# A change to a kernel

A Trainium2 kernel in raw Bass. Each change is traced through the code before it is run; then its result is given, and at the end why.

## The inputs

From the reference program:

~~~python
D_MODEL = 1024
BATCH = 1
SEQ = 512
DEPTH = 1
D_FF = 2816
POOL_WIDTH = D_MODEL // 2
POOL_WINDOWS = (2, 4, 8, 16)
N_POOL_GROUPS = len(POOL_WINDOWS)
POOL_GROUP = POOL_WIDTH // N_POOL_GROUPS
HEAD_DIM = 64
N_HEADS = D_MODEL // HEAD_DIM
N_KV_HEADS = N_HEADS // 8
GQA_GROUP = N_HEADS // N_KV_HEADS
WINDOW = 128
BLOCK = 128
ATTN_WIDTH = N_HEADS * HEAD_DIM
KV_WIDTH = N_KV_HEADS * HEAD_DIM
N_BRANCHES = 2
IN_WIDTH = POOL_WIDTH + ATTN_WIDTH + 2 * KV_WIDTH + N_BRANCHES * D_MODEL
RMS_EPS = 1e-6
kernel_name = "hybrid_pool_swa_sink_macaron_layer"
_drawn_inputs = setup_inputs
def setup_inputs(seed: int = 0) -> dict:
    key = jax.random.key(seed)
    ks = jax.random.split(key, 24)
    f32 = jnp.float32
    def nrm(k, shape, fan_in):
        return jax.random.normal(k, shape, f32) * (fan_in ** -0.5)
    def gain(k, shape):
        return jnp.ones(shape, f32) + 0.02 * jax.random.normal(k, shape, f32)
    return {
        "x": jax.random.normal(ks[0], (BATCH, SEQ, D_MODEL), f32),
        "ffn1_norm": gain(ks[1], (D_MODEL,)),
        "ffn1_w_gate": nrm(ks[2], (D_MODEL, D_FF), D_MODEL),
        "ffn1_w_up": nrm(ks[3], (D_MODEL, D_FF), D_MODEL),
        "ffn1_w_down": nrm(ks[4], (D_FF, D_MODEL), D_FF),
        "mix_norm": gain(ks[5], (D_MODEL,)),
        "w_in": nrm(ks[6], (D_MODEL, IN_WIDTH), D_MODEL),
        "pool_w": nrm(ks[7], (N_POOL_GROUPS, POOL_GROUP, POOL_GROUP), POOL_GROUP),
        "pool_scale": gain(ks[8], (POOL_WIDTH,)),
        "w_pool_out": nrm(ks[9], (POOL_WIDTH, D_MODEL), POOL_WIDTH),
        "q_norm": gain(ks[10], (HEAD_DIM,)),
        "k_norm": gain(ks[11], (HEAD_DIM,)),
        "sinks": 0.5 * jax.random.normal(ks[12], (N_HEADS,), f32),
        "w_attn_out": nrm(ks[13], (ATTN_WIDTH, D_MODEL), ATTN_WIDTH),
        "gate_bias": 0.01 * jax.random.normal(ks[14], (N_BRANCHES * D_MODEL,), f32),
        "w_out": nrm(ks[15], (D_MODEL, D_MODEL), D_MODEL),
        "ffn2_norm": gain(ks[16], (D_MODEL,)),
        "ffn2_w_gate": nrm(ks[17], (D_MODEL, D_FF), D_MODEL),
        "ffn2_w_up": nrm(ks[18], (D_MODEL, D_FF), D_MODEL),
        "ffn2_w_down": nrm(ks[19], (D_FF, D_MODEL), D_FF),
    }
def setup_inputs(seed=0):
    import zlib
    import numpy as np
    out = dict(_drawn_inputs(seed))
    spreads = {}
    factors = {'ffn1_norm': 6.111,
     'mix_norm': 5.659,
     'pool_scale': 20.523,
     'q_norm': 45.022,
     'k_norm': 45.226,
     'sinks': 200.0,
     'gate_bias': 33.041,
     'ffn2_norm': 24.849}
    for name, (base, spread) in spreads.items():
        noise = np.random.default_rng([zlib.crc32(name.encode()), seed]).standard_normal(out[name].shape)
        drawn = base * np.exp(spread * noise) if base else spread * noise
        out[name] = __import__('jax').numpy.asarray(drawn.astype(out[name].dtype))
    for name, factor in factors.items():
        out[name] = (out[name] * factor).astype(out[name].dtype)
    return out
~~~

## The kernel

This version passes the check below. Parts that the changes do not touch are left out, as marked.

~~~python
from contextlib import ExitStack
import numpy as np
import concourse.bass as bass
from concourse import mybir
F32 = mybir.dt.float32
F32R = mybir.dt.float32r
ALU = mybir.AluOpType
ACT = mybir.ActivationFunctionType
P = 128
TOK = 512
D = 1024
DT = D // P
FF = 2816
FT = FF // P
POOL_WINDOWS = (2, 4, 8, 16)
PG = len(POOL_WINDOWS)
PAD = max(POOL_WINDOWS)
HD = 64
KV = 2
QT = 8
BLK = 128
NB = TOK // BLK
EPS = 1e-6
MASKED = -1e30
SLOTS = 4
TILES = 8
UNIT = TILES * P
HALF = DT // 2
DOWN = FT * HALF // TILES
U_GU1 = 0
U_DN1 = U_GU1 + 2 * FT
U_POOL = U_DN1 + 2 * DOWN
# ... lines 33 to 35 left out
U_PO = U_Q + QT
U_GATE = U_PO + PG
U_AO = U_GATE + 2 * DT
# ... lines 39 to 41 left out
UNITS = U_DN2 + 2 * DOWN
C_ONES, C_ID, C_HEADS, C_MASK, C_INV = 0, 128, 256, 384, 640
CONSTS = C_INV + PG * PAD
P_N1, P_MIX, P_N2, P_PSC, P_QN, P_KN, P_BIAS, P_SINK = 0, 8, 16, 24, 28, 29, 30, 46
PARAMS = 62
def layer_kernel(nc, x_in, consts_in, params_in, poolw_in, weights_in, out):
    ctx = ExitStack()
    with ctx:
        def sb(name, shape, dt=F32, at=ctx):
            return at.enter_context(nc.sbuf_tensor(name, shape, dt))
        def sem(name):
            return ctx.enter_context(nc.semaphore(name))
        h = sb("h", [P, DT, TOK])
        raw = sb("w_raw", [P, SLOTS, UNIT])
        high = sb("w_high", [P, SLOTS, UNIT], F32R)
        low = sb("w_low", [P, SLOTS, UNIT], F32R)
        consts = sb("consts", [P, CONSTS])
        params = sb("params", [P, PARAMS])
        half_bias = sb("half_bias", [P, 2 * DT])
        rinv = sb("rinv", [P, TOK])
        sq = sb("squares", [P, 2, TOK])
        gt = sq
        acc = sb("sum_of_squares", [P, TOK])
# ... lines 65 to 68 left out
        with ExitStack() as u_scope:
            uh = sb("u_high", [P, DT, TOK], F32R, u_scope)
            ul = sb("u_low", [P, DT, TOK], F32R, u_scope)
            with ExitStack() as s:
                ffn1 = dict(
                    hid_h=sb("hid1_high", [P, FT, TOK], F32R, s), hid_l=sb("hid1_low", [P, FT, TOK], F32R, s),
                    gate=sb("gate1", [P, 2, TOK], F32, s), tanh=sb("tanh1", [P, 2, TOK], F32, s),
                    up=sb("up1", [P, 2, TOK], F32, s))
            with ExitStack() as s:
                pb = sb("pool_branch", [P, DT, TOK], F32, s)
# ... lines 79 to 86 left out
                kn = sb("k_normed", [P, BLK + TOK], F32, s)
                vtok = sb("v_tokens", [P, 1 + NB, P], F32, s)
                rq = sb("rq", [P, NB * QT * KV], F32, s)
                qtmp = sb("rq_tmp", [P, 3, NB * QT * KV], F32, s)
                with ExitStack() as t:
                    q = sb("q", [P, QT, TOK], F32, t)
                with ExitStack() as t:
                    oh = sb("attn_high", [P, QT, TOK], F32R, t)
# ... lines 95 to 97 left out
                    ol = sb("attn_low", [P, QT, TOK], F32R, t)
                    with ExitStack() as v:
                        mix_h = sb("mixed_high", [P, PG, TOK], F32R, v)
                        mix_l = sb("mixed_low", [P, PG, TOK], F32R, v)
                        xp = sb("pool_in", [P, PAD + TOK], F32, v)
# ... lines 103 to 117 stand in the diff
                        smx = sb("score_max", [P, 2, 4], F32, v)
                        nmax = sb("neg_max", [P, 2, 4], F32, v)
                        rows = sb("row_sums", [P, 2, 4], F32, v)
                        esink = sb("exp_sink", [P, 2, 4], F32, v)
# ... lines 122 to 128 left out
        with ExitStack() as s:
            ffn2 = dict(
                hid_h=sb("hid2_high", [P, FT, TOK], F32R, s), hid_l=sb("hid2_low", [P, FT, TOK], F32R, s),
                gate=sb("gate2", [P, 2, TOK], F32, s), tanh=sb("tanh2", [P, 2, TOK], F32, s),
                up=sb("up2", [P, 2, TOK], F32, s))
            uh2 = sb("u2_high", [P, DT, TOK], F32R, s)
# ... lines 135 to 144 stand in the diff
        pw_high = sem("pw_high")
        pw_low = sem("pw_low")
        h_ready = [None] + [sem(f"h_ready{n}") for n in (1, 2)]
        u_high = [sem(f"u_high_done{n}") for n in range(3)]
        u_low = [sem(f"u_low_done{n}") for n in range(3)]
# ... lines 150 to 171 left out
        k_ready = sem("k_ready")
        v_scaled = sem("v_scaled")
        v_turned = sem("v_turned")
        v_ready = sem("v_ready")
        q_ready = sem("q_ready")
        q_squared = sem("q_squared")
        q_summed = sem("q_summed")
        q_var = sem("q_var")
        q_root = sem("q_root")
        rq_ready = sem("rq_ready")
        pb_ready = sem("pb_ready")
        q_block_high = sem("q_block_high_done")
        q_block_low = sem("q_block_low_done")
        k_block_high = sem("k_block_high_done")
        k_block_low = sem("k_block_low_done")
        v_block_high = sem("v_block_high_done")
        v_block_low = sem("v_block_low_done")
        rq_now_ready = sem("rq_now_ready")
        scored = sem("scored")
        mask_set = sem("mask_set")
        masked = sem("masked")
# ... lines 193 to 195 left out
        exp_done = sem("exp_done")
# ... lines 197 to 202 left out
        weighed = sem("weighed")
        attn_high = sem("attn_high_done")
        attn_low = sem("attn_low_done")
        gate_scaled = sem("gate_scaled")
# ... lines 207 to 211 left out
        merged_low = sem("merged_low_done")
        final_ready = sem("final_ready")
# ... lines 214 to 239 stand in the diff
                sp.dma_start(out[:, c, :], h[:, c, :]).then_inc(stored, 16)
            sp.wait_ge(stored, 16 * DT)
        @block.tensor
        def _(pe):
            def passes(bank, s, tile, xh, xl, start, stop):
                wh = high[:, s, tile * P:(tile + 1) * P]
                wl = low[:, s, tile * P:(tile + 1) * P]
                o = psum[:, bank, :]
# ... lines 248 to 281 stand in the diff
                        xl = F["hid_l"][:, bass.ds(2 * c2 + kk, 1), :].rearrange("p a t -> p (a t)")
                        mm = passes(HALF * half + m, s, 2 * m + kk, xh, xl,
                                    start and kk == 0, stop and kk == 1)
                    if stop and m < HALF - 1:
                        mm.then_inc(F["down_tile"], 1)
                mm.then_inc(unit_used, 1)
            def ffn_down(base, F):
                for half in range(2):
                    b = base + half * DOWN
                    pe.wait_ge(F["hidden_low"], FT if half else FT - 2)
                    down_unit(b, b % SLOTS, 0, half, F, start=True)
                    with pe.Fori(0, 2) as i:
                        for j in range(SLOTS):
                            down_unit(b + 1 + SLOTS * i + j, (b + 1 + j) % SLOTS, 1 + SLOTS * i + j, half, F)
# ... lines 296 to 306 stand in the diff
                pe.wait_ge(pooled_low, g + 1)
                if g == 0:
# ... lines 309 to 315 left out
            def q_sums(c):
                pe.wait_ge(q_squared, c + 1)
                for b in range(NB):
                    col = b * QT * KV + c * KV
# ... lines 320 to 329 stand in the diff
            proj(U_K)
            pe.wait_ge(pool_scaled, 2)
            proj(U_V)
# ... lines 333 to 350 left out
            for b in range(NB):
                mm = pe.transpose(psum[:, 3, b * P:(b + 1) * P], vraw[:, b * BLK:(b + 1) * BLK], ident)
            mm.then_inc(v_turned, 1)
            for c in range(4, QT):
                pe.wait_ge(q_ready, c - 3)
                proj(U_Q + c)
                q_sums(c - 1)
# ... lines 358 to 371 stand in the diff
                    q_sums(QT - 1)
            def scores(nb, j):
                pe.wait_ge(masked, 16 * nb + 4 * j + 1)
# ... lines 375 to 377 left out
                for hh in range(2):
                    for kv in range(KV):
# ... lines 380 to 383 left out
                        mm = pe.matmul(o, qs_l[r, 2 * j + hh, :], ks_h[r, :], start=False, stop=True)
                mm.then_inc(scored, 1)
            def gate(nb, j, tiles=range(TILES)):
                project(U_GATE + SLOTS * nb + j, j, (1, 2, 3, 2)[j], uh, ul, tiles=tiles)
            def turn(nb, j):
                pe.wait_ge(probs_ready, 4 * nb + j + 1)
                for k in range(2):
                    for a in range(4):
                        hh, kv = a // KV, a % KV
                        col = (kv * 2 + hh) * BLK
                        mm = pe.transpose(psum[:, 6 + k, col:col + BLK], prob[:, j % 2, a, k * BLK:(k + 1) * BLK], ident)
                mm.then_inc(turned, 1)
            def weigh(nb, j):
                pe.wait_ge(pt_low, 8 * nb + 2 * j + 2)
                pe.wait_ge(attn_low, 8 * nb + 2 * j + 1)
                if j == 0:
                    pe.wait_ge(v_block_low, nb + 1)
                o = psum[:, 0, :]
                for k in range(2):
                    pe.matmul(o, vs_h[:, k, :], pt_h[:, k, :], start=(k == 0), stop=False)
# ... lines 404 to 434 stand in the diff
            for j in range(SLOTS):
                project(U_WO + j, j, j, mg_h, mg_l, merged_low if j == 0 else None)
            for j in range(SLOTS):
                pe.wait_ge(h_ready[2], j + 1)
                project(U_WO + SLOTS + j, j, j, mg_h, mg_l)
            ffn_up(2, U_GU2, ffn2, uh2, ul2)
# ... lines 441 to 448 stand in the diff
                act.wait_ge(raw_landed[s], 16 * i)
                act.activation(high[:, s, :], raw[:, s, :], ACT.Copy).then_inc(high_done, 1)
            def next_unit(u0, i=0):
                refill(u0 + SLOTS + SLOTS * i, u0 % SLOTS, u0 // SLOTS + 2 + i)
            def scale_high(n, c):
                if n:
                    act.wait_ge(h_ready[n], c + 1)
                else:
                    act.wait_ge(x_landed[c // 2], 16)
                act.activation(u_of[n][0][:, bass.ds(c, 1), :], h[:, bass.ds(c, 1), :], ACT.Identity,
                               scale=at(gains[n], c)).then_inc(u_high[n], 1)
# ... lines 460 to 465 left out
                act.activation(sq[:, 1, :], sq[:, 0, :], ACT.Sqrt).then_inc(root_ready, 1)
            def ffn_up(base, F):
# ... lines 468 to 477 stand in the diff
                                       ).then_inc(F["hidden_high"], 1)
            def down_half(b, n, half):
                with act.Fori(0, 2) as i:
# ... lines 481 to 488 left out
                if b + 10 + SLOTS < UNITS:
                    next_unit(b + 10)
                if n:
# ... lines 492 to 501 stand in the diff
                square(0, c, c)
                if c == 3:
                    refill(2, 2, 1, first=True)
            refill(3, 3, 1, first=True)
            root(0)
# ... lines 507 to 512 stand in the diff
            def mixed_part(g):
                act.wait_ge(mixed_done, g + 1)
                act.activation(mix_h[:, g, :], psum[:, g % 2, :], ACT.Identity,
                               scale=params[:, P_PSC + g:P_PSC + g + 1]).then_inc(mixed_high, 1)
            def q_square(c):
                act.wait_ge(q_ready, c + 1)
                if c >= 2:
                    act.wait_ge(q_summed, c - 1)
                act.activation(qsq[:, c % 2, :], q[:, c, :], ACT.Square).then_inc(q_squared, 1)
            act.wait_ge(h_ready[1], DT)
# ... lines 523 to 547 left out
            next_unit(U_Q + 2)
            act.wait_ge(k_var, 1)
            act.activation(sq[:, 0, :], sq[:, 1, :], ACT.Sqrt).then_inc(k_root, 1)
# ... lines 551 to 579 stand in the diff
                act.activation(to, gt[:, j % 2:j % 2 + 1, :], ACT.Tanh, scale=0.5,
                               bias=half_bias[:, bass.ds(4 * nb + j, 1)]).then_inc(gate_tanh, 1)
            def turned_part(nb, j):
                act.wait_ge(turned, 4 * nb + j + 1)
                for k in range(2):
                    act.activation(pt_h[:, k, :], psum[:, 6 + k, :], ACT.Copy).then_inc(pt_high, 1)
            def attn_part(nb, j):
                act.wait_ge(weighed, 4 * nb + j + 1)
                for kv in range(KV):
                    r = slice(kv * HD, (kv + 1) * HD)
# ... lines 590 to 628 stand in the diff
                act.wait_ge(merged, m + 1)
                act.activation(mg_h[:, bass.ds(m, 1), :], gt[:, j % 2:j % 2 + 1, :], ACT.Copy).then_inc(merged_high, 1)
            with act.Fori(0, 2) as i:
# ... lines 632 to 646 left out
            for u in range(b + SLOTS, UNITS - SLOTS):
                next_unit(u)
        @block.gpsimd
        def _(pool):
# ... lines 651 to 659 stand in the diff
                pool.wait_ge(k_block_high, nb + 1)
                pool.tensor_tensor(ks_l[:, :], kn[:, bass.ds(nb * BLK, 2 * BLK)], ks_h[:, :],
                                   ALU.subtract).then_inc(k_block_low, 1)
            def stage_v(nb):
                pool.wait_ge(v_block_high, nb + 1)
                pool.tensor_tensor(vs_l[:, :, :], vtok[:, bass.ds(nb, 2), :], vs_h[:, :, :],
                                   ALU.subtract).then_inc(v_block_low, 1)
            def normalize(nb, j):
                pool.wait_ge(rden_done, 4 * nb + j + 1)
# ... lines 669 to 689 stand in the diff
            for u in range(UNITS // SLOTS * SLOTS, UNITS):
                low_part(u, u % SLOTS)
        @block.vector
        def _(dve):
            steps = [0]
            def then(ins):
                steps[0] += 1
                ins.then_inc(link, 1)
                dve.wait_ge(link, steps[0])
# ... lines 699 to 702 left out
            def scale_low(n, c):
                dve.wait_ge(u_high[n], c + 1)
                hi, lo = u_of[n]
                dve.scalar_tensor_tensor(out=tile(lo, c), in0=tile(h, c), scalar=at(gains[n], c), in1=tile(hi, c),
                                         op0=ALU.mult, op1=ALU.subtract).then_inc(u_low[n], 1)
# ... lines 708 to 714 left out
            def newton(y, v, t):
                then(dve.tensor_tensor(t, y, y, ALU.mult))
                then(dve.tensor_tensor(t, t, v, ALU.mult))
                then(dve.tensor_scalar(t, t, -0.5, 1.5, ALU.mult, ALU.add))
# ... lines 719 to 731 left out
                        dve.tensor_tensor(g, psum[:, 4 + 2 * k, :], rinv[:, :], ALU.mult).then_inc(F["gate_scaled"], 1)
                        dve.wait_ge(unit_used, base + 2 * f + 2)
                        dve.tensor_tensor(v, psum[:, 5 + 2 * k, :], rinv[:, :], ALU.mult).then_inc(F["up_scaled"], 1)
# ... lines 735 to 743 left out
            def down_half(b, F, half, n):
# ... lines 745 to 763 left out
                lowp(3)
                for j in range(HALF):
# ... lines 766 to 776 stand in the diff
            ffn_up(U_GU1, ffn1)
            clear_sum(1)
            down_half(U_DN1, ffn1, 0, 1)
            down_half(U_DN1 + DOWN, ffn1, 1, 1)
            norm_factor(1)
            dve.memset(xp[:, 0:PAD], 0.0)
# ... lines 783 to 789 stand in the diff
                    dve.wait_ge(pooled_low, g)
                scaled(U_POOL + g, xp[:, PAD:PAD + TOK], pool_scaled)
                dve.wait_ge(pool_scaled, g + 1)
                src, k = xp[:, :], 1
                for n in range(g + 1):
                    to = win[:, n % 2, :]
# ... lines 796 to 828 left out
            dve.tensor_scalar(sq[:, 1, :], psum[:, 3, :], 1.0 / HD, EPS, ALU.mult, ALU.add).then_inc(k_var, 1)
# ... lines 830 to 834 left out
            dve.scalar_tensor_tensor(out=kn[:, BLK:BLK + TOK], in0=kraw[:, :], scalar=params[:, P_KN:P_KN + 1],
                                     in1=acc[:, :], op0=ALU.mult, op1=ALU.mult).then_inc(k_ready, 1)
            scaled(U_Q + 4, q[:, 4, :], q_ready)
            dve.wait_ge(v_turned, 1)
# ... lines 839 to 852 stand in the diff
                                         scalar=params[:, P_QN:P_QN + 1], in1=qs_h[:, :, :],
                                         op0=ALU.mult, op1=ALU.subtract).then_inc(q_block_low, 1)
            def block_factors(nb):
                if isinstance(nb, int) and nb == 0:
                    pass
                else:
                    dve.wait_ge(exp_done, 20 * nb)
# ... lines 860 to 866 stand in the diff
                    hh, kv = a // KV, a % KV
                    dve.tensor_tensor_reduce(prob[:, b, a, :], psum[:, 4 + kv, hh * 2 * BLK:(hh + 1) * 2 * BLK],
                                             mask[:, :], 1.0, 4 * MASKED, ALU.add, ALU.max,
                                             smax[:, b, a:a + 1]).then_inc(masked, 1)
                dve.wait_ge(masked, 16 * nb + 4 * j + 5)
                dve.wait_ge(rq_now_ready, nb + 1)
                dve.tensor_tensor(smx[:, b, :], smax[:, b, :], rqn[:, 4 * j:4 * j + 4], ALU.mult).then_inc(max_a, 1)
# ... lines 874 to 879 left out
            def denominators(nb, j):
                b = j % 2
                dve.wait_ge(exp_done, 20 * nb + 5 * j + 5)
                dve.tensor_tensor(den[:, b, :], rows[:, b, :], esink[:, b, :], ALU.add).then_inc(den_done, 1)
                dve.wait_ge(den_done, 4 * nb + j + 1)
                dve.reciprocal(rden[:, b, :], den[:, b, :]).then_inc(rden_done, 1)
            def gate(nb, j):
                dve.wait_ge(unit_used, U_GATE + SLOTS * nb + j + 1)
                dve.tensor_tensor(gt[:, j % 2, :], psum[:, (1, 2, 3, 2)[j], :], rinv[:, :], ALU.mult
                                  ).then_inc(gate_scaled, 1)
            def pool_gate(nb, j):
                dve.wait_ge(gate_tanh, 4 * nb + j + 1)
                m = tile(pb, 2 * nb + j)
                dve.scalar_tensor_tensor(out=m, in0=gt[:, j, :], scalar=1.0, in1=m, op0=ALU.add, op1=ALU.mult
                                         ).then_inc(pool_gated, 1)
            def turned_part(nb, j):
                for k in range(2):
                    dve.wait_ge(pt_high, 8 * nb + 2 * j + k + 1)
                    dve.tensor_tensor(pt_l[:, k, :], psum[:, 6 + k, :], pt_h[:, k, :], ALU.subtract).then_inc(pt_low, 1)
            def attn_part(nb, j):
                for kv in range(KV):
                    dve.wait_ge(attn_high, 8 * nb + 2 * j + kv + 1)
                    r = slice(kv * HD, (kv + 1) * HD)
                    at_block = (r, slice(2 * j, 2 * j + 2), bass.ds(nb * BLK, BLK))
# ... lines 904 to 944 stand in the diff
                    o = gt[:, j % 2, :]
                    dve.wait_ge(unit_used, U_AO + m + 1)
                    dve.scalar_tensor_tensor(out=o, in0=tile(th_attn, m), scalar=1.0, in1=psum[:, 4 + j, :],
                                             op0=ALU.add, op1=ALU.mult).then_inc(attn_gated, 1)
                    dve.wait_ge(attn_gated, m + 1)
                    dve.tensor_tensor(o, o, tile(pb, m), ALU.add).then_inc(merged, 1)
                    dve.wait_ge(merged_high, m + 1)
                    dve.tensor_tensor(tile(mg_l, m), o, tile(mg_h, m), ALU.subtract).then_inc(merged_low, 1)
# ... lines 953 to 965 left out
    return np.concatenate(list(tiles), axis=1)
# ... lines 967 to 981 left out
    for part in (wp, wk, wv, pair(wq)):
# ... lines 983 to 989 left out
    for nb in range(NB):
# ... lines 991 to 1004 left out
    before = np.where(i[None] > i[:, None], 0.0, MASKED)
# ... lines 1006 to 1018 left out
    params = np.concatenate([
        cols(w["ffn1_norm"]), cols(w["mix_norm"]), cols(w["ffn2_norm"]), cols(w["pool_scale"]),
        np.tile(w["q_norm"], KV)[:, None], np.tile(w["k_norm"], KV)[:, None],
        bias.reshape(-1, P).T, np.repeat(sinks, P, axis=0)], axis=1)
# ... lines 1023 to 1036 left out
~~~

## The check

Each version is built for the chip and then run in the instruction-level simulator with its race detector on. The run must end, and the outputs must be finite and agree with the reference within bounds. A version can fail by a data race, a semaphore race, a deadlock, NaN or inf, wrong values, a read of memory that it has not written, or a refusal by the build. The simulator fills memory that was never written with NaN and refuses most reads of bytes that still belong to an earlier tile.

## Change 1, to the kernel above

~~~diff
--- before.py
+++ after.py
@@ -103,15 +103,15 @@
                         win = sb("window_sums", [P, 2, PAD + TOK], F32, v)
                         pooled = sb("pooled", [P, TOK], F32, v)
                     with ExitStack() as v:
+                        prob = sb("probs", [P, 2, 4, 2 * BLK], F32, v)
+                        pt_h = sb("probsT_high", [P, 2, 4 * BLK], F32R, v)
+                        pt_l = sb("probsT_low", [P, 2, 4 * BLK], F32R, v)
                         qs_h = sb("q_block_high", [P, QT, BLK], F32R, v)
                         qs_l = sb("q_block_low", [P, QT, BLK], F32R, v)
                         ks_h = sb("k_block_high", [P, 2 * BLK], F32R, v)
                         ks_l = sb("k_block_low", [P, 2 * BLK], F32R, v)
                         vs_h = sb("v_block_high", [P, 2, P], F32R, v)
                         vs_l = sb("v_block_low", [P, 2, P], F32R, v)
-                        prob = sb("probs", [P, 2, 4, 2 * BLK], F32, v)
-                        pt_h = sb("probsT_high", [P, 2, 4 * BLK], F32R, v)
-                        pt_l = sb("probsT_low", [P, 2, 4 * BLK], F32R, v)
                         mask = sb("mask_now", [P, 2 * BLK], F32, v)
                         smax = sb("raw_max", [P, 2, 4], F32, v)
                         msink = sb("sink_minus_max", [P, 2, 4], F32, v)
@@ -135,10 +135,14 @@
             ul2 = sb("u2_low", [P, DT, TOK], F32R, s)
         psum = ctx.enter_context(nc.psum_tensor("psum", [P, 8, TOK], F32))
         raw_landed = [sem(f"raw_landed{s}") for s in range(SLOTS)]
+        first_landed = sem("first_landed")
+        first_high = sem("first_high")
+        first_low = sem("first_low")
         high_done = sem("high_done")
         low_done = sem("low_done")
         unit_used = sem("unit_used")
-        small_landed = sem("small_landed")
+        params_landed = sem("params_landed")
+        consts_landed = sem("consts_landed")
         poolw_landed = sem("poolw_landed")
         x_landed = [sem(f"x_landed{i}") for i in range(DT // 2)]
         init_done = sem("init_done")
@@ -214,26 +218,40 @@
         stored = sem("stored")
         gains = (params[:, P_N1:P_N1 + DT], params[:, P_MIX:P_MIX + DT], params[:, P_N2:P_N2 + DT])
         u_of = ((uh, ul), (uh, ul), (uh2, ul2))
+        def lows(u):
+            return u - 1
         def at(t, k, n=1):
             return t[:, bass.ds(k, n)]
         block = ctx.enter_context(nc.Block())
         @block.sync
         def _(sp):
-            sp.dma_start(params[:, :], params_in).then_inc(small_landed, 16)
             def load(u, s):
                 sp.dma_start(raw[:, s, :], weights_in[bass.ds(u, 1), :, :].rearrange("a p n -> p (a n)")
                              ).then_inc(raw_landed[s], 16)
-            load(0, 0)
+            def load_x(i):
+                sp.dma_start(h[:, 2 * i:2 * i + 2, :], x_in[:, 2 * i:2 * i + 2, :]).then_inc(x_landed[i], 16)
+            sp.dma_start(params[:, :], params_in).then_inc(params_landed, 16)
+            load_x(0)
+            for part, landed in ((slice(0, UNIT // 2), first_landed), (slice(UNIT // 2, UNIT), raw_landed[0])):
+                sp.dma_start(raw[:, 0, part], weights_in[0, :, part]).then_inc(landed, 16)
+            for i in range(1, DT // 2):
+                load_x(i)
             load(1, 1)
-            sp.dma_start(consts[:, :], consts_in).then_inc(small_landed, 16)
             load(2, 2)
+            sp.dma_start(consts[:, :], consts_in).then_inc(consts_landed, 16)
             load(3, 3)
-            with sp.Fori(1, UNITS // SLOTS) as i:
+            sp.wait_ge(first_low, 3)
+            load(4, 0)
+            load(5, 1)
+            for u in (6, 7):
+                sp.wait_ge(low_done, lows(u - SLOTS))
+                load(u, u % SLOTS)
+            with sp.Fori(2, UNITS // SLOTS) as i:
                 for s in range(SLOTS):
-                    sp.wait_ge(low_done, SLOTS * i + s - SLOTS + 1)
+                    sp.wait_ge(low_done, lows(SLOTS * i + s - SLOTS))
                     load(SLOTS * i + s, s)
             for u in range(UNITS // SLOTS * SLOTS, UNITS):
-                sp.wait_ge(low_done, u - SLOTS + 1)
+                sp.wait_ge(low_done, lows(u - SLOTS))
                 load(u, u % SLOTS)
             for c in range(DT):
                 sp.wait_ge(final_ready, c + 1)
@@ -248,34 +266,41 @@
                 pe.matmul(o, wh, xh, start=start, stop=False)
                 pe.matmul(o, wh, xl, start=False, stop=False)
                 return pe.matmul(o, wl, xh, start=False, stop=stop)
-            def project(u, s, bank, xh, xl, x_ready=None, tiles=range(TILES)):
-                if tiles[0] == 0:
-                    pe.wait_ge(low_done, u + 1)
+            def project(u, s, bank, xh, xl, x_ready=None, tiles=range(TILES), first_lows=None):
+                if tiles[0] == 0 and first_lows is None:
+                    pe.wait_ge(low_done, lows(u))
                 for c in tiles:
+                    if first_lows is not None and c % HALF == 0:
+                        pe.wait_ge(first_low, first_lows[c // HALF])
                     if x_ready is not None:
                         pe.wait_ge(x_ready, c + 1)
                     mm = passes(bank, s, c, xh[:, c, :], xl[:, c, :], c == 0, c == TILES - 1)
                 if tiles[-1] == TILES - 1:
                     mm.then_inc(unit_used, 1)
             def sum_of_squares(n):
+                if n == 0:
+                    pe.wait_ge(consts_landed, 16)
                 pe.wait_ge(summed[n], DT + 1)
                 pe.matmul(psum[:, 0, :], ones, acc[:, :], start=True, stop=True).then_inc(ss_ready, 1)
-            def gate_up(base, f, k, F, xh, xl, x_ready=None, first=False):
-                if not first:
-                    pe.wait_ge(F["gate_scaled"], f - 1)
-                project(base + 2 * f, 2 * k, 4 + 2 * k, xh, xl, x_ready)
-                if not first:
-                    pe.wait_ge(F["up_scaled"], f - 1)
+            def gate_up(base, f, k, F, xh, xl):
+                pe.wait_ge(F["gate_scaled"], f - 1)
+                project(base + 2 * f, 2 * k, 4 + 2 * k, xh, xl)
+                pe.wait_ge(F["up_scaled"], f - 1)
                 project(base + 2 * f + 1, 2 * k + 1, 5 + 2 * k, xh, xl)
             def ffn_up(n, base, F, xh, xl):
-                gate_up(base, 0, 0, F, xh, xl, u_low[n], first=True)
-                sum_of_squares(n)
-                gate_up(base, 1, 1, F, xh, xl, first=True)
+                project(base, 0, 4, xh, xl, u_low[n], first_lows=None if n else (1, 2))
+                if n:
+                    sum_of_squares(n)
+                project(base + 1, 1, 5, xh, xl, first_lows=None if n else (3, 3))
+                if not n:
+                    sum_of_squares(n)
+                project(base + 2, 2, 6, xh, xl)
+                project(base + 3, 3, 7, xh, xl)
                 with pe.Fori(1, FT // 2) as i:
                     for k in range(2):
                         gate_up(base, 2 * i + k, k, F, xh, xl)
             def down_unit(u, s, c2, half, F, start=False, stop=False):
-                pe.wait_ge(low_done, u + 1)
+                pe.wait_ge(low_done, lows(u))
                 for m in range(HALF):
                     for kk in range(2):
                         xh = F["hid_h"][:, bass.ds(2 * c2 + kk, 1), :].rearrange("p a t -> p (a t)")
@@ -296,11 +321,10 @@
                     down_unit(b + DOWN - 2, (b + DOWN - 2) % SLOTS, DOWN - 2, half, F)
                     pe.wait_ge(F["hidden_low"], FT)
                     down_unit(b + DOWN - 1, (b + DOWN - 1) % SLOTS, DOWN - 1, half, F, stop=True)
-            pe.wait_ge(small_landed, 32)
             ffn_up(0, U_GU1, ffn1, uh, ul)
             ffn_down(U_DN1, ffn1)
             def proj_bank(u):
-                return 4 + u % SLOTS
+                return 4 + (u - U_POOL) % SLOTS
             def proj(u, x_ready=None):
                 project(u, u % SLOTS, proj_bank(u), uh, ul, x_ready)
             def pool_mix(g):
@@ -320,10 +344,11 @@
                     mm = pe.matmul(psum[:, 2, col:col + KV], qsq[:, c % 2, b * BLK:(b + 1) * BLK], head_cols,
                                    start=True, stop=True, skip_group_check=True)
                 mm.then_inc(q_summed, 1)
+            pe.wait_ge(h_ready[1], HALF + 1)
+            proj(U_POOL, u_low[1])
+            sum_of_squares(1)
             pe.wait_ge(h_ready[1], DT)
-            proj(U_POOL, u_low[1])
             proj(U_POOL + 1)
-            sum_of_squares(1)
             proj(U_POOL + 2)
             proj(U_POOL + 3)
             pe.wait_ge(pool_scaled, 1)
@@ -358,14 +383,14 @@
             pe.wait_ge(mixed_low, PG)
             for i in range(PG):
                 u = U_PO + i
-                pe.wait_ge(low_done, u + 1)
+                pe.wait_ge(low_done, lows(u))
                 if i < 2:
                     pe.wait_ge(q_ready, 6 + 2 * i)
                 else:
                     pe.wait_ge(pb_ready, 2 * i - 2)
                 for m in range(2):
                     for c in range(PG):
-                        mm = passes(4 + 2 * (i % 2) + m, u % SLOTS, m * PG + c, mix_h[:, c, :], mix_l[:, c, :],
+                        mm = passes(6 - 2 * (i % 2) + m, u % SLOTS, m * PG + c, mix_h[:, c, :], mix_l[:, c, :],
                                     c == 0, c == PG - 1)
                 mm.then_inc(unit_used, 1)
                 if i == 0:
@@ -404,31 +429,36 @@
                     pe.matmul(o, vs_h[:, k, :], pt_l[:, k, :], start=False, stop=False)
                     mm = pe.matmul(o, vs_l[:, k, :], pt_h[:, k, :], start=False, stop=(k == 1))
                 mm.then_inc(weighed, 1)
-            def attention_block(nb):
-                scores(nb, 0)
-                gate(nb, 0)
-                scores(nb, 1)
-                gate(nb, 1)
-                turn(nb, 0)
-                scores(nb, 2)
-                weigh(nb, 0)
-                gate(nb, 2)
-                turn(nb, 1)
-                scores(nb, 3)
-                weigh(nb, 1)
-                gate(nb, 3, range(0, TILES // 2))
-                turn(nb, 2)
-                gate(nb, 3, range(TILES // 2, TILES))
-                weigh(nb, 2)
-                turn(nb, 3)
-                weigh(nb, 3)
+            def step(nb, j):
+                before = (nb, j - 1) if j else (nb - 1, SLOTS - 1)
+                scores(nb, j)
+                gate(nb, j, range(0, TILES // 2))
+                turn(*before)
+                gate(nb, j, range(TILES // 2, TILES))
+                weigh(*before)
+            gate(0, 0, range(0, 2))
             pe.wait_ge(pb_ready, DT)
+            scores(0, 0)
+            gate(0, 0, range(2, TILES))
             with pe.Fori(0, NB - 1) as nb:
-                attention_block(nb)
-            attention_block(NB - 1)
+                for j in range(1, SLOTS):
+                    step(nb, j)
+                step(nb + 1, 0)
+            for j in range(1, SLOTS):
+                step(NB - 1, j)
+            early, late = range(0, TILES // 2), range(TILES // 2, TILES)
+            pe.wait_ge(masked, 16 * NB + 1)
+            pe.wait_ge(attn_low, 8 * NB - 3)
+            project(U_AO, 0, 4, oh, ol, tiles=early)
+            turn(NB - 1, SLOTS - 1)
+            project(U_AO + 1, 1, 5, oh, ol, tiles=early)
+            weigh(NB - 1, SLOTS - 1)
+            project(U_AO, 0, 4, oh, ol, tiles=range(TILES // 2, TILES - 2))
             pe.wait_ge(attn_low, 8 * NB + 1)
-            for j in range(SLOTS):
-                project(U_AO + j, j, 4 + j, oh, ol)
+            project(U_AO, 0, 4, oh, ol, tiles=range(TILES - 2, TILES))
+            project(U_AO + 1, 1, 5, oh, ol, tiles=late)
+            project(U_AO + 2, 2, 6, oh, ol)
+            project(U_AO + 3, 3, 7, oh, ol)
             for j in range(SLOTS):
                 pe.wait_ge(attn_gated, j + 1)
                 project(U_AO + SLOTS + j, j, 4 + j, oh, ol)
@@ -441,8 +471,6 @@
             ffn_down(U_DN2, ffn2)
         @block.scalar
         def _(act):
-            for i in range(DT // 2):
-                act.dma_start(h[:, 2 * i:2 * i + 2, :], x_in[:, 2 * i:2 * i + 2, :]).then_inc(x_landed[i], 16)
             def refill(u, s, i=0, first=False):
                 if not first:
                     act.wait_ge(unit_used, u - SLOTS + 1)
@@ -468,10 +496,10 @@
                 with act.Fori(0, FT // 2) as i:
                     for k in range(2):
                         f = 2 * i + k
+                        next_unit(base + 2 * k, i)
                         act.wait_ge(F["gate_scaled"], f + 1)
                         act.activation(F["tanh"][:, k, :], F["gate"][:, k, :], ACT.Tanh, scale=0.5
                                        ).then_inc(F["gate_tanh"], 1)
-                        next_unit(base + 2 * k, i)
                         next_unit(base + 2 * k + 1, i)
                         act.wait_ge(F["hidden"], f + 1)
                         act.activation(F["hid_h"][:, bass.ds(f, 1), :], F["up"][:, k:k + 1, :], ACT.Copy
@@ -492,10 +520,14 @@
                     for j in range(HALF):
                         c = HALF * half + j
                         square(n, c, c)
-            act.wait_ge(small_landed, 32)
+            act.wait_ge(params_landed, 16)
             scale_high(0, 0)
-            refill(0, 0, 1, first=True)
-            for c in range(1, DT):
+            act.wait_ge(first_landed, 16)
+            act.activation(high[:, 0, 0:UNIT // 2], raw[:, 0, 0:UNIT // 2], ACT.Copy).then_inc(first_high, 1)
+            scale_high(0, 1)
+            act.wait_ge(raw_landed[0], 16)
+            act.activation(high[:, 0, UNIT // 2:UNIT], raw[:, 0, UNIT // 2:UNIT], ACT.Copy).then_inc(high_done, 1)
+            for c in range(2, DT):
                 scale_high(0, c)
             refill(1, 1, 1, first=True)
             for c in range(DT):
@@ -507,6 +539,16 @@
             ffn_up(U_GU1, ffn1)
             down_half(U_DN1, 1, 0)
             down_half(U_DN1 + DOWN, 1, 1)
+            def stage_qk(nb):
+                if not (isinstance(nb, int) and nb == 0):
+                    act.wait_ge(scored, 4 * nb)
+                act.activation(qs_h[:, :, :], q[:, :, bass.ds(nb * BLK, BLK)], ACT.Identity,
+                               scale=params[:, P_QN:P_QN + 1]).then_inc(q_block_high, 1)
+                act.activation(ks_h[:, :], kn[:, bass.ds(nb * BLK, 2 * BLK)], ACT.Copy).then_inc(k_block_high, 1)
+            def stage_v(nb):
+                if not (isinstance(nb, int) and nb == 0):
+                    act.wait_ge(weighed, 4 * nb)
+                act.activation(vs_h[:, :, :], vtok[:, bass.ds(nb, 2), :], ACT.Copy).then_inc(v_block_high, 1)
             def pooled_part(g):
                 act.wait_ge(pooled_ready, g + 1)
                 act.activation(pl_h[:, g, :], pooled[:, :], ACT.Copy).then_inc(pooled_high, 1)
@@ -551,29 +593,26 @@
             for c in range(3, QT):
                 q_square(c)
                 next_unit(U_Q + c)
+            act.wait_ge(k_ready, 2)
+            act.wait_ge(v_ready, 2)
+            stage_qk(0)
+            stage_v(0)
             for i in range(PG):
                 next_unit(U_PO + i)
                 for m in range(2):
-                    act.activation(pb[:, 2 * i + m, :], psum[:, 4 + 2 * (i % 2) + m, :], ACT.Copy
+                    act.activation(pb[:, 2 * i + m, :], psum[:, 6 - 2 * (i % 2) + m, :], ACT.Copy
                                    ).then_inc(pb_ready, 1)
                 if i == 1:
                     act.wait_ge(q_var, 1)
                     act.activation(qtmp[:, 1, :], qtmp[:, 0, :], ACT.Sqrt).then_inc(q_root, 1)
-            def stage_qk(nb):
-                act.wait_ge(masked, 16 * nb + 1)
-                act.activation(qs_h[:, :, :], q[:, :, bass.ds(nb * BLK, BLK)], ACT.Identity,
-                               scale=params[:, P_QN:P_QN + 1]).then_inc(q_block_high, 1)
-                act.activation(ks_h[:, :], kn[:, bass.ds(nb * BLK, 2 * BLK)], ACT.Copy).then_inc(k_block_high, 1)
-            def stage_v(nb):
-                act.wait_ge(attn_low, 8 * nb + 1)
-                act.activation(vs_h[:, :, :], vtok[:, bass.ds(nb, 2), :], ACT.Copy).then_inc(v_block_high, 1)
-            def exps(nb, j):
+            def exps(nb, j, heads):
                 act.wait_ge(max_done, 8 * nb + 2 * j + 2)
-                for a in range(4):
+                for a in heads:
                     act.activation(prob[:, j % 2, a, :], prob[:, j % 2, a, :], ACT.Exp,
                                    bias=nmax[:, j % 2, a:a + 1], scale=rqn[:, 4 * j + a:4 * j + a + 1],
                                    accum_out=rows[:, j % 2, a:a + 1]).then_inc(exp_done, 1)
-                act.activation(esink[:, j % 2, :], msink[:, j % 2, :], ACT.Exp).then_inc(exp_done, 1)
+                if 3 in heads:
+                    act.activation(esink[:, j % 2, :], msink[:, j % 2, :], ACT.Exp).then_inc(exp_done, 1)
             def gate(nb, j):
                 act.wait_ge(gate_scaled, 4 * nb + j + 1)
                 to = gt[:, j:j + 1, :] if j < 2 else th_attn[:, bass.ds(2 * nb + j - 2, 1), :]
@@ -590,39 +629,29 @@
                     act.activation(oh[r, 2 * j:2 * j + 2, bass.ds(nb * BLK, BLK)],
                                    psum[r, 0, kv * 2 * BLK:(kv + 1) * 2 * BLK].rearrange("p (a t) -> p a t", a=2),
                                    ACT.Copy).then_inc(attn_high, 1)
-            def attention_block(nb, last):
-                exps(nb, 0)
-                next_unit(U_GATE, nb)
-                gate(nb, 0)
-                exps(nb, 1)
-                next_unit(U_GATE + 1, nb)
-                gate(nb, 1)
-                turned_part(nb, 0)
-                exps(nb, 2)
-                attn_part(nb, 0)
-                next_unit(U_GATE + 2, nb)
-                gate(nb, 2)
-                turned_part(nb, 1)
-                exps(nb, 3)
-                attn_part(nb, 1)
-                turned_part(nb, 2)
-                next_unit(U_GATE + 3, nb)
-                gate(nb, 3)
-                if not last:
+            def step(nb, j):
+                before = (nb, j - 1) if j else (nb - 1, SLOTS - 1)
+                if j == SLOTS - 1 and not (isinstance(nb, int) and nb == NB - 1):
                     stage_qk(nb + 1)
-                attn_part(nb, 2)
-                turned_part(nb, 3)
-                attn_part(nb, 3)
-                if not last:
-                    stage_v(nb + 1)
-            act.wait_ge(q_ready, QT)
-            act.wait_ge(k_ready, 2)
-            act.wait_ge(v_ready, 2)
-            stage_qk(0)
-            stage_v(0)
+                exps(nb, j, (0, 1))
+                turned_part(*before)
+                exps(nb, j, (2, 3))
+                next_unit(U_GATE + j, nb)
+                gate(nb, j)
+                attn_part(*before)
+                if j == 0:
+                    stage_v(nb)
+            exps(0, 0, range(4))
+            next_unit(U_GATE)
+            gate(0, 0)
             with act.Fori(0, NB - 1) as nb:
-                attention_block(nb, False)
-            attention_block(NB - 1, True)
+                for j in range(1, SLOTS):
+                    step(nb, j)
+                step(nb + 1, 0)
+            for j in range(1, SLOTS):
+                step(NB - 1, j)
+            turned_part(NB - 1, SLOTS - 1)
+            attn_part(NB - 1, SLOTS - 1)
             def merge_part(i, j):
                 m = SLOTS * i + j
                 next_unit(U_AO + j, i)
@@ -651,9 +680,9 @@
             def low_part(u, s):
                 pool.wait_ge(high_done, u + 1)
                 pool.tensor_tensor(low[:, s, :], raw[:, s, :], high[:, s, :], ALU.subtract).then_inc(low_done, 1)
-            for s in range(SLOTS):
-                low_part(s, s)
-            with pool.Fori(1, (U_GATE + SLOTS) // SLOTS) as i:
+            low_part(2, 2)
+            low_part(3, 3)
+            with pool.Fori(1, U_GATE // SLOTS) as i:
                 for s in range(SLOTS):
                     low_part(SLOTS * i + s, s)
             def stage_k(nb):
@@ -669,21 +698,24 @@
                 p = prob[:, j % 2, :, :]
                 pool.tensor_tensor(p, p, rden[:, j % 2, :].unsqueeze(2).to_broadcast([P, 4, 2 * BLK]),
                                    ALU.mult).then_inc(probs_ready, 1)
-            def attention_block(nb, last):
-                for j in range(SLOTS):
-                    if j == 3:
-                        normalize(nb, j)
-                    low_part(U_GATE + SLOTS + SLOTS * nb + j, j)
-                    if j < 3:
-                        normalize(nb, j)
-                if not last:
+            def step(nb, j):
+                if j == SLOTS - 1 and not (isinstance(nb, int) and nb == NB - 1):
                     stage_k(nb + 1)
-                    stage_v(nb + 1)
+                normalize(nb, j)
+                low_part(U_GATE + SLOTS + SLOTS * nb + j, j)
+                if j == 0 and not (isinstance(nb, int) and nb == 0):
+                    stage_v(nb)
             stage_k(0)
             stage_v(0)
+            for s in range(SLOTS):
+                low_part(U_GATE + s, s)
+            step(0, 0)
             with pool.Fori(0, NB - 1) as nb:
-                attention_block(nb, False)
-            attention_block(NB - 1, True)
+                for j in range(1, SLOTS):
+                    step(nb, j)
+                step(nb + 1, 0)
+            for j in range(1, SLOTS):
+                step(NB - 1, j)
             with pool.Fori(U_AO // SLOTS + 1, UNITS // SLOTS) as i:
                 for s in range(SLOTS):
                     low_part(SLOTS * i + s, s)
@@ -766,11 +798,20 @@
                     c = HALF * half + j
                     add_square(n, c, c)
             clear_sum(0)
-            dve.wait_ge(small_landed, 32)
+            dve.wait_ge(params_landed, 16)
             dve.tensor_scalar(half_bias[:, :], params[:, P_BIAS:P_BIAS + 2 * DT], 0.5, None, ALU.mult
                               ).then_inc(init_done, 1)
-            for c in range(DT):
+            def first_part(s, part, ready, count):
+                dve.wait_ge(ready, count)
+                dve.tensor_tensor(low[:, s, part], raw[:, s, part], high[:, s, part], ALU.subtract
+                                  ).then_inc(first_low, 1)
+            scale_low(0, 0)
+            first_part(0, slice(0, UNIT // 2), first_high, 1)
+            scale_low(0, 1)
+            first_part(0, slice(UNIT // 2, UNIT), high_done, 1)
+            for c in range(2, DT):
                 scale_low(0, c)
+            first_part(1, slice(0, UNIT), high_done, 2)
             for c in range(DT):
                 add_square(0, c, c)
             norm_factor(0)
@@ -783,7 +824,7 @@
             then(dve.memset(win[:, :, 0:PAD], 0.0))
             def scaled(u, to, done):
                 dve.wait_ge(unit_used, u + 1)
-                dve.tensor_tensor(to, psum[:, 4 + u % SLOTS, :], rinv[:, :], ALU.mult).then_inc(done, 1)
+                dve.tensor_tensor(to, psum[:, 4 + (u - U_POOL) % SLOTS, :], rinv[:, :], ALU.mult).then_inc(done, 1)
             def pooling(g):
                 w = POOL_WINDOWS[g]
                 if g:
@@ -839,14 +880,6 @@
             dve.tensor_copy(vtok[:, 1:1 + NB, :].rearrange("p a b -> p (a b)"), psum[:, 3, :]).then_inc(v_ready, 1)
             for c in range(5, QT):
                 scaled(U_Q + c, q[:, c, :], q_ready)
-            dve.wait_ge(q_summed, QT)
-            dve.tensor_scalar(qtmp[:, 0, :], psum[:, 2, 0:NB * QT * KV], 1.0 / HD, EPS, ALU.mult, ALU.add
-                              ).then_inc(q_var, 1)
-            dve.wait_ge(q_root, 1)
-            then(dve.reciprocal(rq[:, :], qtmp[:, 1, :]))
-            newton(rq[:, :], qtmp[:, 0, :], qtmp[:, 2, :])
-            then(dve.scalar_tensor_tensor(out=rq[:, :], in0=rq[:, :], scalar=float(HD) ** -0.5, in1=qtmp[:, 2, :],
-                                          op0=ALU.mult, op1=ALU.mult))
             def stage(nb):
                 dve.wait_ge(q_block_high, nb + 1)
                 dve.scalar_tensor_tensor(out=qs_l[:, :, :], in0=q[:, :, bass.ds(nb * BLK, BLK)],
@@ -860,7 +893,7 @@
                 dve.tensor_copy(rqn[:, :], rq[:, bass.ds(nb * QT * KV, QT * KV)]).then_inc(rq_now_ready, 1)
             def maxima(nb, j):
                 b = j % 2
-                dve.wait_ge(mask_set, 1)
+                dve.wait_ge(mask_set, nb + 1)
                 dve.wait_ge(scored, 4 * nb + j + 1)
                 dve.memset(spare[:, :], 0.0)
                 for a in range(4):
@@ -904,41 +937,45 @@
                     dve.tensor_tensor(ol[at_block],
                                       psum[r, 0, kv * 2 * BLK:(kv + 1) * 2 * BLK].rearrange("p (a t) -> p a t", a=2),
                                       oh[at_block], ALU.subtract).then_inc(attn_low, 1)
-            def attention_block(nb, last):
-                maxima(nb, 0)
-                gate(nb, 0)
-                denominators(nb, 0)
-                maxima(nb, 1)
-                pool_gate(nb, 0)
-                gate(nb, 1)
-                denominators(nb, 1)
-                turned_part(nb, 0)
-                maxima(nb, 2)
-                pool_gate(nb, 1)
-                attn_part(nb, 0)
-                gate(nb, 2)
-                denominators(nb, 2)
-                turned_part(nb, 1)
-                maxima(nb, 3)
-                attn_part(nb, 1)
-                denominators(nb, 3)
-                turned_part(nb, 2)
-                gate(nb, 3)
-                if not last:
-                    dve.tensor_copy(mask[:, :], consts[:, C_MASK:C_MASK + 2 * BLK]).then_inc(mask_set, 1)
-                    block_factors(nb + 1)
-                    stage(nb + 1)
-                attn_part(nb, 2)
-                turned_part(nb, 3)
-                attn_part(nb, 3)
             dve.memset(mask[:, 0:BLK], MASKED).then_inc(mask_set, 1)
+            dve.wait_ge(consts_landed, 16)
             dve.tensor_copy(mask[:, BLK:2 * BLK], consts[:, C_MASK + BLK:C_MASK + 2 * BLK]).then_inc(masked, 1)
-            block_factors(0)
             dve.memset(den[:, :, :], 0.0).then_inc(attn_low, 1)
             stage(0)
+            dve.wait_ge(q_summed, QT)
+            dve.tensor_scalar(qtmp[:, 0, :], psum[:, 2, 0:NB * QT * KV], 1.0 / HD, EPS, ALU.mult, ALU.add
+                              ).then_inc(q_var, 1)
+            dve.wait_ge(q_root, 1)
+            then(dve.reciprocal(rq[:, :], qtmp[:, 1, :]))
+            newton(rq[:, :], qtmp[:, 0, :], qtmp[:, 2, :])
+            then(dve.scalar_tensor_tensor(out=rq[:, :], in0=rq[:, :], scalar=float(HD) ** -0.5, in1=qtmp[:, 2, :],
+                                          op0=ALU.mult, op1=ALU.mult))
+            block_factors(0)
+            maxima(0, 0)
+            denominators(0, 0)
+            gate(0, 0)
+            def step(nb, j):
+                before = (nb, j - 1) if j else (nb - 1, SLOTS - 1)
+                if j == 0:
+                    dve.tensor_copy(mask[:, :], consts[:, C_MASK:C_MASK + 2 * BLK]).then_inc(mask_set, 1)
+                    block_factors(nb)
+                maxima(nb, j)
+                if j == SLOTS - 1 and not (isinstance(nb, int) and nb == NB - 1):
+                    stage(nb + 1)
+                if j in (1, 2):
+                    pool_gate(nb, j - 1)
+                turned_part(*before)
+                denominators(nb, j)
+                gate(nb, j)
+                attn_part(*before)
             with dve.Fori(0, NB - 1) as nb:
-                attention_block(nb, False)
-            attention_block(NB - 1, True)
+                for j in range(1, SLOTS):
+                    step(nb, j)
+                step(nb + 1, 0)
+            for j in range(1, SLOTS):
+                step(NB - 1, j)
+            turned_part(NB - 1, SLOTS - 1)
+            attn_part(NB - 1, SLOTS - 1)
             with dve.Fori(0, 2) as i:
                 for j in range(SLOTS):
                     m = SLOTS * i + j
~~~

### Trace

1. Hunks in order.
 - Buffers: `prob`, `pt_h`, `pt_l` move ahead of `qs_h`…`vs_l`.
 - Semaphores: `first_landed`, `first_high`, `first_low` are added, and `small_landed` is split.
 - SP: `lows(u)=u-1`; x loads move here; unit 0 loads in halves.
 - PE: `project` gains `first_lows`; `ffn_up` is reordered; `proj_bank` uses `(u - U_POOL)`; `sum_of_squares(1)` is earlier; the pooled projection uses banks `6 - 2*(i%2)+m`; `step` pipelines the blocks; U_AO is split.
 - ACT: the first units, `stage_qk`/`stage_v`, `exps` halves and `step`.
 - Pool: it starts at unit 2, and units 84..87 come after staging.
 - DVE: `first_part`, mask counts, `stage(0)` before `rq`, `step`.

2. Space and aliasing. The printed scope holds `mix_h` 0..8192, `mix_l` to 16384, `xp` to 18496, `win` to 22720 and `pooled` to 24768. The new one holds `prob` 0..8192, `pt_h` to 12288, `pt_l` to 16384, `qs_h` to 20480, `qs_l` to 24576, then `ks`, `vs` and `mask` from 28672. The total is unchanged.
 Does the earlier `stage_qk(0)` overwrite live data? PE still reads `mix_h`/`mix_l` for U_PO, but those bytes lie only under `prob`, `pt_h` and `pt_l`. `prob` is first written by `maxima(0,0)` after `scored`, and PE issues that after all U_PO matmuls; MATMULs complete in program order, as the Trainium skill's TensorE page says. `qs_h` lies on `xp`/`win`. ACT's `q_square(7)` waited `q_ready` 8, after DVE's pooling. `pooled` had its last reads before `pooled_low` 4, then PE's mix and ACT's `mixed_part(3)`. Closed.

3. Weight counts. Pool counts from unit 2, so unit u is done at `low_done` u-1: unit 2 gives 1, unit 83 gives 82, unit 181 gives 180. Units 0 and 1 use `first_low` 1, 2, 3, all from DVE. Tiles 0..3 are columns 0..511, exactly the first half, matching `first_lows[c // HALF]`.
 `load(4, 0)` and `load(5, 1)` wait `first_low` 3, after both raw slots have been read. Slot 0's semaphore gets 16 from the second half and 32 from unit 4, and `next_unit(0)` asks 16*2. `high_done` still rises once per unit. Pool covers 2, 3, 4..83, 84..87, 88..103, 104..179, 180, 181: none missing.

4. Start-up order. ACT does scale 0, half, scale 1, half, scales 2..7, unit 1; DVE follows the same order. `first_part(1, ...)` waits `high_done` 2 and precedes the additions of squares; ACT reaches unit 1 before its first square, so there is no cycle. Constants: PE waits `consts_landed` before `ones`. DVE's inverse constants are in left-out pooling lines, but pooling follows `norm_factor(0)`, whose sum comes from that PE matmul.

5. Banks of the projections. With U_POOL 66, the layout constants put U_K 70, U_V 71, U_Q 72, U_PO 80 and U_GATE 84 (three definitions are left out). Banks become 4..7 for the pool units, 4 for K, 5 for V, and 6, 7, 4, 5, 6, 7, 4, 5 for Q. U_PO 0 uses 6, 7 after `q_ready` 6 (c=4, 5); U_PO 1 uses 4, 5 after 8. U_PO 2 and 3 wait `pb_ready` 2 and 4. ACT reads the same formula.
 `proj(U_POOL)` on bank 4 waits `h_ready[1]` 5, when bank 4's down result has been taken; the sum uses bank 0, already free. Bank 5 and up wait DT.

6. Does moving staging ahead of units 84..87 deadlock? Pool's `stage_k(0)` needs ACT's `stage_qk(0)`, which needs K, V and all of q. None needs unit 84. DVE's `stage(0)` then reaches `q_summed` 8, given by PE in U_PO 0 on units ≤83. `q_root` comes from ACT at i=1 after `q_var`. No cycle.

7. First trip. PE's two gate tiles write bank 1, whose mix results were consumed before `mixed_low` 4. `scores(0,0)` waits `pb_ready` 8 and `masked` 1, the latter from the right-half mask copy, so `maxima(0,0)` is ordered after both mask writes.

8. Middle trip, `step(1,2)`.
 - PE scores waits `masked` 16+8+1=25, the reads of (1,1). `turn(1,1)` waits `probs_ready` 6, from Pool's previous step. The late gate half follows, then `weigh(1,1)` with `pt_low` 12 and `attn_low` 11, meaning part (1,0).
 - ACT exps 0 and 1, `turned_part(1,1)`, exps 2 and 3, then the refill, which needs the gate's unit finished before `weigh`; DVE's gate needs `exp_done` 35, already issued. `attn_part` follows `weigh`. The waits run forward only.
 - Is `prob[:,0]` overwritten before `turn(1,0)`? `maxima(1,2)` waits `scored`, and PE did `turn(1,0)` in the previous step. `pt_h` is rewritten after `turned`, after the earlier `weigh`.

9. Gate buffers. Bank 2 serves j=1 and j=3 with no direct wait. `scores(nb,1)` waits maxima (nb,0), which DVE issues after gate (nb-1,3); `scores(nb,3)` likewise covers (nb,1). `gt` slot 0 is rewritten by gate (nb+1,0) after a denominators wait on exps that ACT issues after its tanh (nb,2). `pool_gate(nb,0)` and (nb,1) precede gates 2 and 3.

10. Block edge. `stage_qk(nb)` waits `scored` 4nb, so the old q and k blocks have been read. `stage_v` waits `weighed` 4nb and sits in step (nb,0), before `weigh(nb,0)` needs `v_block_low` nb+1. `block_factors` waits `exp_done` 20nb. The mask copy gives `mask_set` nb+1, which `maxima` awaits. `oh` may share bytes with `q`, but writes block nb while staging reads nb+1. The block-ready waits of `scores` are left out.

11. Last trip. `masked` totals 1+64=65=16*NB+1, so banks 4, 5 are free. `attn_low` 29 covers pairs to (3,1), tiles 0..3. `weigh(3,3)` waits 31, tiles 4, 5; 33 covers 6, 7. `unit_used` rises for 100 then 101. Banks 6, 7 were released by `pt_low` 32. Merge's `gt` writes follow `attn_high` 32, after ACT's last tanh.

12. New operands: DVE's subtraction takes SBUF fp32/fp32r on all partitions, the operation Pool did. No operand meets a rule against it.

13. Weighing: no fault found. The riskiest access is the early `stage_qk(0)` write into reused bytes, closed by the buffer order and `q_square(7)`. Left-out lines keep some doubt. The forecast is that it passes.

Verdict before the run: it passes the check (chance of passing: 86 in 100).

### Result

The version passed the check.

## Why change 1 passed

A near version failed with a data race:

~~~text
RaceCondition: Single-core race (core 0)
READ(mask_now) without proper synchronization with prior op WRITE(mask_now) which is DVE instruction #316, but this READ is only synchronized with DVE instructions through #313.
Prior Instruction I-4824 : DVE TensorCopy out=[dt.float32@mask_now_set:[[256, 128], [1, 256]]] in=[dt.float32@consts_set+384:[[704, 128], [1, 256]]]  update:S[mask_set]++1
[cut]
~~~

From that version to this one:

~~~diff
--- before.py
+++ after.py
@@ -894,5 +894,5 @@
             def maxima(nb, j):
                 b = j % 2
-                dve.wait_ge(mask_set, 1)
+                dve.wait_ge(mask_set, nb + 1)
                 dve.wait_ge(scored, 4 * nb + j + 1)
                 dve.memset(spare[:, :], 0.0)
~~~

The place where the near version broke is the mask. `dve.tensor_copy(mask[:, :], consts[:, C_MASK:C_MASK + 2 * BLK]).then_inc(mask_set, 1)` now runs in `step` at `j == 0`, just before `maxima(nb, j)` reads `mask`. The left-half memset makes `mask_set` 1 and the copies for blocks 1, 2 and 3 make it 2, 3 and 4, so `dve.wait_ge(mask_set, nb + 1)` waits for exactly that block's copy.

The near version waited for 1, which the memset already meets. Its message names the TensorCopy into `mask_now` as the unsynchronized write, DVE #316, covered only through #313. The reader is likely the first `tensor_tensor_reduce`. `scored` does not help: `stage(nb + 1)` and the `attn_low` increments PE awaits come before the copy.

In the starting kernel the copy preceded `attn_part(nb, 2)`. `weigh(nb, 3)` waits for its `attn_low`, and PE then issues `scores(nb + 1, 0)`, so `scored` covered the copy although `maxima` waited for 1.

The deciding rule, from the message and the Trainium skill, is that VectorE program order alone does not order a read after a write. The skill also measured one intervening DVE op removing the stale read. Here the `rqn` copy and the `spare` memset intervene, so harm on a chip is unclear; not run.

The trace in hindsight. Step 10 decided it: "The mask copy gives `mask_set` nb+1, which `maxima` awaits". The counts 2, 3 and 4 for blocks 1 to 3 bear it out, and step 7 closes block 0. Step 13 ranked the early `stage_qk(0)` write as riskiest; that write is safe as argued, but the near run shows the mask wait was an equally thin place. Steps 4, 5 and 10 rested partly on left-out lines: the inverse constants, three unit definitions with the h-ready increments, and the block waits of `scores`. The pass settles those doubts for the simulator only.

To carry over. When pipelining moves a refill of a reused buffer next to its reader on VectorE, check that the reader's wait counts that very refill. A count met by the first fill may have been enough only because a cross-engine chain followed the refill in the old order.
